# A change to a kernel

A Trainium2 kernel in Tile. Each change is traced through the code before it is run; then its result is given, and at the end why.

## The inputs

From the reference program:

~~~python
D_MODEL = 1024
BATCH = 1
SEQ = 1024
DEPTH = 2
N_A_LAYERS = DEPTH // 2
N_B_LAYERS = DEPTH - N_A_LAYERS
SSM_GROUP = 16
SSM_GROUPS = D_MODEL // SSM_GROUP
SSM_STATE = 64
DT_MIN = 0.001
DT_MAX = 0.1
HEAD_DIM = 64
HEADS_PER_GROUP = D_MODEL // HEAD_DIM
DILATED_GROUPS = ((128, 1), (512, 4), (2048, 16))
N_DIL = len(DILATED_GROUPS)
BAND = DILATED_GROUPS[0][0] // DILATED_GROUPS[0][1]
MAX_DIL = max(d for _, d in DILATED_GROUPS)
ATT_WIDTH = N_DIL * HEADS_PER_GROUP * HEAD_DIM
MERGED_WIDTH = HEADS_PER_GROUP * HEAD_DIM
NEG_BIG = -1e30
REL_BUCKETS = 32
REL_MAX_DIST = 2048
D_FF = 2816
CONV_WIDTH = 3
DN_ALPHA = (2.0 * DEPTH) ** 0.25
DN_BETA = (8.0 * DEPTH) ** -0.25
LN_EPS = 1e-5
kernel_name = 'yoco_s5_dilated_attn_deepnorm_trunk'
~~~

The reference program's inputs, by name, type and shape:

~~~text
x: float32 [1, 1024, 1024]
s5_lam_re: float32 [1, 64, 64]
s5_lam_im: float32 [1, 64, 64]
s5_log_dt: float32 [1, 64]
s5_b_re: float32 [1, 64, 64, 16]
s5_b_im: float32 [1, 64, 64, 16]
s5_c_re: float32 [1, 64, 16, 64]
s5_c_im: float32 [1, 64, 16, 64]
s5_d: float32 [1, 64, 16]
s5_w_glu: float32 [1, 1024, 1024]
s5_b_glu: float32 [1, 1024]
s5_w_out: float32 [1, 1024, 1024]
attn_w_kv: float32 [1024, 6144]
attn_w_q: float32 [1, 1024, 3072]
attn_w_out: float32 [1, 1024, 1024]
rel_bias: float32 [32, 48]
ffn_w_up: float32 [2, 1024, 5632]
ffn_conv_w: float32 [2, 3, 5632]
ffn_conv_b: float32 [2, 5632]
ffn_w_down: float32 [2, 2816, 1024]
ln_gain: float32 [2, 2, 1024]
ln_bias: float32 [2, 2, 1024]
~~~

## The kernel

This version passes the check below. Parts that the changes do not touch are left out, as marked.

~~~python
import math
from contextlib import ExitStack
import numpy as np
import concourse.bass as bass
import concourse.tile as tile
from concourse import mybir
from concourse.bass import ds, ts
F32 = mybir.dt.float32
F32R = mybir.dt.float32r
I32 = mybir.dt.int32
AF = mybir.ActivationFunctionType
ALU = mybir.AluOpType
AX = mybir.AxisListType
PSUM = bass.MemoryType.PSUM
DRAM = bass.MemoryType.DRAM
P = 128
D = 1024
T = 1024
KT = 8
DFF = 2816
NF = DFF // P
ALPHA = (2.0 * 2) ** 0.25
# ... lines 23 to 25 left out
        self.net, self.pool, self.bufs = net, pool, bufs
    def tile(self, shape, dt, tag, name=None):
        bufs = self.bufs[tag] if tag in self.bufs else self.bufs["other"]
        return self.pool.tile(shape, dt, tag=tag, name=self.net.nm(name or tag), bufs=bufs)
class Net:
# ... lines 31 to 34 left out
    def pool(self, name, ctx=None, space=None, **bufs):
        kw = {} if space is None else {"space": space}
        p = (ctx or self.ctx).enter_context(self.tc.tile_pool(name=name, bufs=1, **kw))
        return Pool(self, p, bufs)
    def nm(self, s):
        self.n += 1
        return f"{s}_{self.n}"
    def persistent(self):
        nc, tc = self.nc, self.tc
        self.cp = self.pool("cp", other=1)
        self.ident = self.cp.tile([P, P], F32, "ident")
        self.lnT = self.cp.tile([P, 4, 2, KT], F32, "lnT")
        self.small = self.pool("small", other=3, fac=8)
    def load_persistent(self):
        self.nc.sync.dma_start(self.ident[:], self.a["ident"])
        self.nc.sync.dma_start(self.lnT[:], self.a["lnT"])
    def weight_pools(self, nw, nraw):
        self.rawp = self.pool("rawp", raw=nraw)
        self.wp = self.pool("wp", w=nw)
    def wload(self, src, pool=None, tag="w"):
        nc = self.nc
        pool = pool or self.wp
        raw = self.rawp.tile([P, D], F32, "raw", "raw")
        nc.sync.dma_start(raw[:], src)
        hi = pool.tile([P, D], F32R, tag, "wh")
        lo = pool.tile([P, D], F32R, tag, "wl")
        self.split(raw[:], hi[:], lo[:])
        return hi, lo
    def split(self, x, hi, lo, eng=None):
        nc = self.nc
        nc.scalar.copy(hi, x)
        (eng or nc.vector).tensor_tensor(out=lo, in0=x, in1=hi.bitcast(F32), op=ALU.subtract)
    def mm3(self, out, lh, ll, rh, rl, first, last):
        nc = self.nc
        nc.tensor.matmul(out, lh, rh, start=first, stop=False)
        nc.tensor.matmul(out, lh, rl, start=False, stop=False)
        nc.tensor.matmul(out, ll, rh, start=False, stop=last)
    def alloc_T(self, pool, name):
        return [[None] * 2 for _ in range(KT)]
    def type1(self, ps, w, xT, halves=(0, 1)):
        wh = w[0][:].rearrange("p (k c) -> p k c", k=KT)
        wl = w[1][:].rearrange("p (k c) -> p k c", k=KT)
        for hf in halves:
            o = ps[:, hf * 512 : hf * 512 + 512]
            for k in range(KT):
                x = xT[k][hf]
                self.mm3(o, wh[:, k, :], wl[:, k, :], x[:, 0, :], x[:, 1, :], k == 0, k == KT - 1)
    def ln_stats(self, acc):
        nc, sp = self.nc, self.small
        st = sp.tile([P, 2, 6], F32, "st")
        for h in range(2):
            nc.vector.bn_stats(out=st[:, h, :], in_=acc[:, h * 512 : h * 512 + 512])
# ... lines 87 to 100 left out
    def ln_apply(self, acc):
        mv, r = self.ln_stats(acc)
        self.nc.vector.tensor_scalar(
            out=acc[:], in0=acc[:], scalar1=mv[:, 0:1], scalar2=r[:], op0=ALU.subtract, op1=ALU.mult
        )
    def ln_affine(self, acc, gb, eng):
        eng.tensor_tensor(out=acc[:], in0=acc[:], in1=gb[0][:], op=ALU.mult)
        eng.tensor_tensor(out=acc[:], in0=acc[:], in1=gb[1][:], op=ALU.add)
    def ln_final(self, acc, gb, tt):
        nc = self.nc
        mv, r = self.ln_stats(acc)
        nc.vector.scalar_tensor_tensor(
            out=acc[:], in0=acc[:], scalar=mv[:, 0:1], in1=gb[0][:], op0=ALU.subtract, op1=ALU.mult
        )
        if tt < 6:
            nc.scalar.mul(acc[:], acc[:], r[:])
            nc.gpsimd.tensor_tensor(out=acc[:], in0=acc[:], in1=gb[1][:], op=ALU.add)
        else:
            nc.vector.scalar_tensor_tensor(
                out=acc[:], in0=acc[:], scalar=r[:], in1=gb[1][:], op0=ALU.mult, op1=ALU.add
            )
    def load_gb(self, pool, i, tag="x"):
        r = []
        for j in range(2):
            t = pool.tile([P, D], F32, tag, "gb")
            self.nc.sync.dma_start(t[:], self.a["ln"][i, j : j + 1, :].broadcast_to([P, D]))
            r.append(t)
# ... lines 128 to 226 stand in the diff
    oh = np.zeros((64, NG, LB), np.float32)
    for g, dil in enumerate((1, 4, 16)):
        for j in range(LB):
            d = 255 - j
            if g < 2:
                ok, dist = 0 <= d <= 128, d * dil
            else:
                ok, dist = d >= 0 and d % 4 == 0, d * 4
            if ok:
                oh[t5_bucket(dist), g, j] = 1.0
            else:
                oh[32, g, j] = 1.0
    return oh
def t5_bucket(dist):
    exact = 16
    if dist < exact:
        return int(dist)
    dd = np.float32(max(dist, 1))
    large = exact + int(np.array(np.log(dd / exact) / math.log(2048 / exact) * (32 - exact)).astype(np.int64))
    return min(large, 31)
def attn_bias_rows(net, pool, ps1):
    nc, a = net.nc, net.a
# ... lines 249 to 253 left out
    net.brow = net.dp.tile([NG, 16, LB], F32, name="brow")
    for g in range(NG):
        raw = pool.tile([P, 2, 512], F32, "s", "oh")
        nc.sync.dma_start(raw[0:64, 0, 0:LB], a["onehot"][:, g])
        ps = ps1.tile([P, 512], F32, "t", "bps")
        nc.tensor.matmul(ps[0:32, 0:LB], rb[:, g, :], raw[0:64, 0, 0:LB], start=True, stop=True)
        nc.scalar.copy(raw[0:16, 1, 0:LB], ps[0:16, 0:LB])
        nc.sync.dma_start(net.brow[g], raw[0:16, 1, 0:LB])
def attn_bias(net):
    net.bscr = []
    for g in range(NG):
        scr = net.dp.tile([16, P, LB], F32, name=f"bscr{g}")
        net.nc.gpsimd.dma_start(scr[:], net.brow[g].unsqueeze(1).broadcast_to([16, P, LB]))
        net.bscr.append(scr)
def skew(scr, h0, q0, qstep, nq):
    ap = scr[:]
    off = ap.offset + h0 * P * LB + q0 * (LB - 1) + 127
    return bass.AP(ap.tensor, off, [[qstep * (LB - 1), nq], [P * LB, 2], [1, 256]])
def tok_cols(xh, g, j):
    if g == 0:
        q = (j % 4) * P
        return slice(q, q + P)
    return slice(j // 2, 512, 4)
def tile_half(g, j):
    return j // 4 if g == 0 else j % 2
def value_tile(net, blk, j, hT, ws, ps, st):
    nc, g = net.nc, blk // 2
    hf = tile_half(g, j)
    for k in range(KT):
        x = hT[k][hf]
        cols = tok_cols(x, g, j)
        wh, wl = (w[:, (k % 2) * 512 : (k % 2) * 512 + 512] for w in ws[k // 2])
        net.mm3(ps, x[:, 0, cols], x[:, 1, cols], wh, wl, k == 0, k == KT - 1)
    (nc.scalar.copy if j % 2 else nc.vector.tensor_copy)(st.rearrange("p a b -> p (a b)"), ps)
    h0 = 4 * (blk % 2)
    nc.sync.dma_start(net.vscr[g, h0 : h0 + 4, :, j, :].rearrange("h p c -> p h c"), st)
def values_first(net, hT, pool):
    net.vscr = net.dp.tile([NG, 8, P, 8, P], F32, name="vscr")
    ws = [net.wload(net.a["w_v"][0, i], **({"pool": pool, "tag": "x"} if i > 1 else {})) for i in range(4)]
    for j in range(4):
        ps = net.psp.tile([P, T], F32, "mm", "v0")
        st = pool.tile([P, 8, P], F32, "x", "vs")
        value_tile(net, 0, j, hT, ws, ps[:, 0:512], st[:, 0:4])
    return ws[:2]
def attention(net, hT, ap, ws):
    nc = net.nc
    net.evn = 0
    for blk in range(2 * NG):
        if blk:
            ws = [net.wload(net.a["w_v"][blk, i], **({"pool": ap, "tag": "q"} if i < 3 else {})) for i in range(4)]
        else:
            ws = ws + [net.wload(net.a["w_v"][0, i], pool=ap, tag="q") for i in (2, 3)]
        for j in range(8) if blk else range(4, 8):
            ps = net.psA.tile([P, 512], F32, "mm", "v")
            st = ap.tile([P, 4, P], F32, "pt", "vs")
            value_tile(net, blk, j, hT, ws, ps[:], st[:])
    net.oscr = net.dp.tile([8, P, T], F32, name="oscr")
    nxt = Pair(net, 0, hT, ap)
    nxt.proj(0)
    for hp in range(8):
# ... lines 314 to 318 left out
        if hp < 7:
            nxt = Pair(net, hp + 1, hT, ap)
            nxt.proj(0)
        oT = pair.output()
    row = [[net.xp.tile([P, 2, 512], F32R, "x", "gT") for k in range(KT)] for _ in range(2)]
    for k in range(KT):
        if k < 7:
            raw = net.rawp.tile([P, T], F32, "raw", "oraw")
            nc.sync.dma_start(raw[:], net.oscr[k])
        else:
            raw = oT
        for hf in range(2):
            x = row[hf][k]
            net.split(raw[:, hf * 512 : hf * 512 + 512], x[:, 0, :], x[:, 1, :], nc.gpsimd if k < 7 else nc.vector)
    return [[row[hf][k] for hf in range(2)] for k in range(KT)]
def proj(net, w, hT, g, isq, ap):
    nc = net.nc
    wh = w[0][:].rearrange("p (k c) -> p k c", k=KT)
    wl = w[1][:].rearrange("p (k c) -> p k c", k=KT)
    X = [ap.tile([P, T], F32R, "q", "qs") for _ in range(2)]
    kl = None if isq else [ap.tile([P, T], F32R, "q", "kl") for _ in range(2)]
    for hf in range(2):
        sl = slice(hf * 512, hf * 512 + 512)
        ps = net.psA.tile([P, 512], F32, "mm", "qk")
        for k in range(KT):
            x = hT[k][hf]
            net.mm3(ps[:], wh[:, k, :], wl[:, k, :], x[:, 0, :], x[:, 1, :], k == 0, k == KT - 1)
        hi, lo = (ap.tile([P, 512], F32R, "qt", n) for n in ("qh", "ql"))
        def view(t, src):
            if g == 0 and not isq:
                return t
            if g == 0:
                return t.rearrange("p (n i r) -> p n r i" if src else "p (n r i) -> p n r i", n=4, r=4)
            return t.rearrange("p (q r) -> p r q" if src else "p (r q) -> p r q", r=4)
        i, h_, l_ = view(ps[:], True), view(hi[:], False), view(lo[:], False)
        if isq:
            nc.scalar.copy(h_, i)
            nc.vector.tensor_tensor(out=l_, in0=i, in1=h_.bitcast(F32), op=ALU.subtract)
        else:
            nc.scalar.mul(h_, i, 0.125)
            nc.vector.scalar_tensor_tensor(
                out=l_, in0=i, scalar=0.125, in1=h_.bitcast(F32), op0=ALU.mult, op1=ALU.subtract
            )
        for h in range(2):
            r = slice(64 * h, 64 * h + 64)
            for c in range(2):
                o = slice(64 * c, 64 * c + 64)
                if isq:
                    nc.sync.dma_start(X[h][o, sl].bitcast(F32), (lo if c else hi)[r].bitcast(F32))
                else:
                    nc.sync.dma_start(X[h][o, sl].bitcast(F32), hi[r].bitcast(F32))
                    nc.sync.dma_start(kl[h][o, sl].bitcast(F32), lo[r].bitcast(F32))
    return X, kl
class Pair:
    def __init__(self, net, hp, hT, ap):
        nc = net.nc
        self.net, self.hp, self.hT, self.ap = net, hp, hT, ap
# ... lines 376 to 381 left out
    def proj(self, g):
        net, hp = self.net, self.hp
        self.qk[g] = [
            proj(net, net.wload(net.a[w][hp, g]), self.hT, g, w == "w_q", self.ap) for w in ("w_q", "w_k")
        ]
    def scores(self, g):
        net, nc, ap, sp, bt = self.net, self.net.nc, self.ap, self.net.asp, self.bt
        if g == 0:
            self.p1 = [ap.tile([P, 8, 256], F32, "p1", "p1") for _ in range(2)]
            self.p4 = [ap.tile([P, 4, 768], F32, "p4", "p4") for _ in range(2)]
# ... lines 392 to 394 left out
        p1, p4, st1, mg = self.p1, self.p4, self.st1, self.mg
        q, k = self.qk[g]
        def ttr(out, s, b, m):
            nc.vector.tensor_tensor_reduce(
                out=out, in0=s, in1=b, scale=1.0, scalar=-3.0e38, op0=ALU.add, op1=ALU.max, accum_out=m
# ... lines 400 to 408 left out
        for h in range(2):
            if g == 0:
                for j in range(4):
                    ps = net.psS.tile([P, 512], F32, "s", "s")
                    for t in range(2):
                        n = 2 * j + t
                        lo = 128 if n == 0 else 0
                        o = ps[:, 256 * t + lo : 256 * t + 256]
                        smm(o, h, slice(n * P, n * P + P), slice((n - 1) * P + lo, n * P + P))
                    for t in range(2):
                        n = 2 * j + t
                        lo = 128 if n == 0 else 0
                        ttr(p1[h][:, n, lo:], ps[:, 256 * t + lo : 256 * t + 256], bt[:, 0, h, lo:], st1[:, h, 0, n : n + 1])
                nm = sp.tile([P, 8], F32, "nm1", "nm1")
                nc.vector.tensor_scalar(out=nm[:], in0=st1[:, h, 0], scalar1=-1.0, scalar2=None, op0=ALU.mult)
                for n in range(8):
                    x = p1[h][:, n, 128 if n == 0 else 0 :]
                    nc.scalar.activation(x, x, AF.Exp, bias=nm[:, n : n + 1], accum_out=st1[:, h, 1, n : n + 1])
            else:
                ps = net.psS.tile([P, 512], F32, "s", "s")
                for r in range(4):
                    sl = slice(r * P, r * P + P)
                    smm(ps[:, r * P : r * P + P], h, sl, sl)
                for r in range(4):
                    ttr(p4[h][:, r, (g - 1) * P : g * P], ps[:, r * P : r * P + P], bt[:, g, h, P:], mg[:, g - 1, h, 2 * r : 2 * r + 1])
                for j in range(2):
                    ps = net.psS.tile([P, 512], F32, "s", "s")
                    for t in range(2):
                        r = 2 * j + t
                        smm(ps[:, t * 256 : t * 256 + 256], h, slice(512 + r * P, 640 + r * P), r)
                    for t in range(2):
                        r = 2 * j + t
                        ttr(p4[h][:, r, g * 256 : g * 256 + 256], ps[:, t * 256 : t * 256 + 256], bt[:, g, h, :], mg[:, g - 1, h, 2 * r + 1 : 2 * r + 2])
                if g == 2 and self.hp == 7:
                    self.exps(h)
    def exps(self, h):
        nc, sp, p4, st4 = self.net.nc, self.net.asp, self.p4[h], self.st4[:, h]
# ... lines 446 to 448 left out
        for c, x in self.tiles4(h):
            nc.scalar.activation(x, x, AF.Exp, bias=nm[:, c : c + 1], accum_out=st4[:, 1, c : c + 1])
    def tiles4(self, h):
        p4 = self.p4[h]
        return [(2 * r + n, p4[:, r, 256:768] if n else p4[:, r, 0:256]) for r in range(4) for n in range(2)]
    def exchange(self, st, n, a, b):
        net, nc = self.net, self.net.nc
# ... lines 456 to 460 left out
        ps = net.psS.tile([P, 512], F32, "s", "x")
# ... lines 462 to 465 left out
    def softmax(self):
# ... lines 467 to 470 left out
        ps = self.exchange(st4[:].rearrange("p h s c -> p (h s c)"), 4, "r", "n")
        for r in range(4):
            R = slice(32 * r, 32 * r + 32)
# ... lines 474 to 478 left out
        for i, s in enumerate((st1, x)):
            nc.vector.tensor_tensor(out=e[:, i], in0=s[:, :, 0], in1=M[:], op=ALU.subtract)
        nc.scalar.activation(e[:], e[:], AF.Exp)
        for i, s in enumerate((st1, x)):
# ... lines 483 to 488 left out
        ps = self.exchange(g[:].rearrange("p h c -> p (h c)"), 2, "n", "a")
        f1 = t([2, 8], "f1")
        nc.vector.tensor_tensor(out=f1[:], in0=e[:, 0], in1=M[:], op=ALU.mult)
        for a in range(4):
            A = slice(32 * a, 32 * a + 32)
            nc.vector.tensor_copy(
                f4[A].rearrange("p h (r n) -> p h r n", r=4), ps[A, :, :, :, a]
# ... lines 496 to 507 left out
    def output(self):
        net, nc, ap, p1, p4 = self.net, self.net.nc, self.ap, self.p1, self.p4
# ... lines 510 to 518 left out
        def transposed(blocks):
            n = len(blocks) * P
            ps = net.psT.tile([P, 512], F32, "s", "t")
            for i, b in enumerate(blocks):
                nc.tensor.transpose(ps[:, i * P : i * P + P], b, net.ident[:])
            t = ap.tile([P, 512], F32, "pt", "pt")
            net.evn += 1
            (nc.scalar.copy if net.evn % 2 else nc.vector.tensor_copy)(t[:, :n], ps[:, :n])
            return t
        def pv(o, pieces):
# ... lines 529 to 534 left out
        for b0, b1 in ((0, 2), (4, 6), (1, 3), (5, 7)):
# ... lines 536 to 543 left out
            for i, b in enumerate((b0, b1)):
                v = V[0][:, b, :]
                c = i * 256
                st, last = b in (0, 4), b in (3, 7)
# ... lines 548 to 581 left out
    net.psA = net.pool("psA", ctx, PSUM, mm=2)
    net.psS = net.pool("psS", ctx, PSUM, s=4)
    net.psT = net.psS
    net.psO = net.pool("psO", ctx, PSUM, o=1)
    net.asp = net.pool("asp", ctx, eye4=1, mask4=1, bd=1, x1=1, y=1, g4=1, other=2)
    net.eye4 = net.asp.tile([P, P], F32, "eye4")
    net.mask4 = net.asp.tile([P, 4], F32, "mask4")
# ... lines 589 to 595 left out
def half_pi_parts():
    r, parts = math.pi / 2, []
    for _ in range(3):
# ... lines 599 to 603 left out
class S5:
    def __init__(self, net, sp, cs, psv, ps1):
        self.net, self.nc = net, net.nc
# ... lines 607 to 609 left out
    def ts(self, x, s1, op0, s2=None, op1=None, e=None):
# ... lines 611 to 615 left out
    def tt(self, x, y, op, e=None):
        o = self.t()
        (e or self.nc.vector).tensor_tensor(out=o[:], in0=x[:], in1=y[:], op=op)
        return o
# ... lines 620 to 628 left out
        return self.ts(self.ts(x, s, ALU.mult, MAGIC, ALU.add, e), MAGIC, ALU.subtract, e=e)
# ... lines 630 to 640 left out
    def together(*gens):
        res, left = [None] * len(gens), list(enumerate(gens))
# ... lines 643 to 672 left out
    def g_sincos(self, th):
# ... lines 674 to 696 left out
        s1 = self.stt(na, 1.0, ALU.add, s, ALU.mult); yield
        s2 = self.tt(s, sq, ALU.mult); yield
        c1 = self.stt(na, 1.0, ALU.add, c, ALU.mult); yield
        c2 = self.tt(c, sq, ALU.mult); yield
# ... lines 701 to 727 left out
    def load_params(self):
# ... lines 729 to 733 left out
        raw = self.s("braw")
# ... lines 735 to 743 left out
    def params(self):
        net, nc, cs = self.net, self.nc, self.cs
        ld, lr, li = self.par
# ... lines 747 to 769 left out
        self.tmp[e2] = [rt[:, i] for i in range(2)]
# ... lines 771 to 781 left out
        self.co, _ = self.together(self.g_coeff(sn, cn, mag, lr, li, rd), self.g_powers(self.pw, 4, e))
        self.npi = cs.tile([P, 32, 9], F32, "npi")
        nc.scalar.mul(self.npi[:], self.pw[:, 1], -1.0)
        self.raw, self.bb = self.bb, [cs.tile([P, 32, 16], F32, f"nb{n}") for n in "ri"]
        self.inputs(0, 8)
    def inputs(self, m0, m1):
        e, ms, sh = self.nc.vector, slice(m0, m1), [P, m1 - m0, 16]
        t = [x[:, : 16 * sh[1]].rearrange("p (m c) -> p m c", c=16) for x in self.big[0]]
        raw, nb = [x[:, ms] for x in self.raw], [x[:, ms] for x in self.bb]
# ... lines 791 to 820 left out
    def g_cmul(self, o, x, y, t, eng, conj=False):
        e = eng.tensor_tensor
        sh = [P, 2] + list(x.shape[2:])
        yr, yi = ((y[:, 0], y[:, 1]) if not isinstance(y, list) else y)
        e(out=t[0], in0=x, in1=yr.unsqueeze(1).broadcast_to(sh), op=ALU.mult); yield
        e(out=t[1], in0=x, in1=yi.unsqueeze(1).broadcast_to(sh), op=ALU.mult); yield
        e(out=o[:, 0], in0=t[0][:, 0], in1=t[1][:, 1], op=ALU.add if conj else ALU.subtract); yield
        e(out=o[:, 1], in0=t[0][:, 1], in1=t[1][:, 0], op=ALU.subtract if conj else ALU.add); yield
    def g_cmulp(self, o, x, y, t, eng):
# ... lines 830 to 832 left out
        e(out=o[0], in0=t[0], in1=t[1], op=ALU.subtract); yield
# ... lines 834 to 845 left out
    def st_c0(self, j):
        S, ps_ = self.S[j], slice(4 * j, 4 * j + 4)
        S["W3"] = [self.sp.tile([P, 4, 9, 16], F32, "w3") for _ in range(2)]
        bz = self.bz[j % 2]
        for i in range(2):
            self.nc.scalar.copy(S["W3"][i][:, :, 0], self.cc[i][:, ps_, :])
            for g in range(2):
                s = slice(64 * g, 64 * g + 64)
                self.nc.scalar.copy(bz[s, i, :, g, :], self.bb[i][s, 4 * j : 4 * j + 4, :])
    def st_w3(self, j, eng):
        ps_ = slice(4 * j, 4 * j + 4)
        pk = [self.pw[:, i, ps_, 1:].unsqueeze(3).broadcast_to([P, 4, 8, 16]) for i in range(2)]
        ck = [w[:, ps_, :].unsqueeze(2).broadcast_to([P, 4, 8, 16]) for w in self.cc]
        t3 = self.big[0 if eng is self.nc.vector else 1]
        t3 = [t[:, :512].rearrange("p (m k c) -> p m k c", m=4, k=8) for t in t3]
        self.cmulp([w[:, :, 1:] for w in self.S[j]["W3"]], ck, pk, t3, eng)
    def st_ra(self, j, eng):
        S, ps_ = self.S[j], slice(4 * j, 4 * j + 4)
# ... lines 864 to 866 left out
        t = self.big[0 if eng is self.nc.vector else 1]
# ... lines 868 to 870 left out
    def st_rq(self, j):
        S = self.S[j]
# ... lines 873 to 877 left out
    def st_rb(self, j, eng):
        S, q = self.S[j], self.S[j]["q"]
        r = S["R"][:].rearrange("p i (m a c) -> p i m a c", m=4, a=2)
        eng.tensor_tensor(out=r[:, 0, :, 1], in0=q[:, 0, 0], in1=q[:, 1, 1], op=ALU.subtract)
        eng.tensor_tensor(out=r[:, 1, :, 1], in0=q[:, 0, 1], in1=q[:, 1, 0], op=ALU.add)
    def st_r8(self, j):
        nc, ps_ = self.nc, slice(4 * j, 4 * j + 4)
# ... lines 885 to 887 left out
        nc.scalar.copy(r8v[:, :, 1:], self.r8[:, ps_].unsqueeze(2).broadcast_to([P, 4, P - 1]))
        self.S[j]["r8"] = r8
    def st_wt(self, j):
        net, nc, ps_, S = self.net, self.nc, slice(4 * j, 4 * j + 4), self.S[j]
# ... lines 892 to 894 left out
        x = [[None, None] for _ in range(2)]
# ... lines 896 to 901 left out
    def st_w1(self, j):
        net, nc, S = self.net, self.nc, self.S[j]
        x = S["wt"]
        W1 = self.s("W1")
        for i in range(2):
            ps = self.ps1.tile([P, 512], F32, "t", "w1")
            for m in range(4):
                for n in range(2):
                    nc.tensor.matmul(
                        ps[:, m * P : m * P + P], x[i][n][:, m * P : m * P + P],
                        (self.neg if n and not i else net.ident)[:], start=(n == 0), stop=(n == 1),
                    )
            nc.scalar.copy(W1[:, i], ps[:])
        S["W1"] = W1
    def st_w2(self, j):
        nc, S = self.nc, self.S[j]
        ps = self.ps1.tile([P, 512], F32, "t", "mr")
# ... lines 919 to 926 left out
        nc.scalar.copy(ms[:], ps[:, 0:P])
# ... lines 928 to 940 left out
    def st_v(self, j):
        S = self.S[j]
        ps = self.psv.tile([P, 2, 512], F32, "v")
# ... lines 944 to 964 left out
    def st_y(self, j):
        nc, S = self.nc, self.S[j]
        Y = self.sp.tile([P, 1024], F32, "Y")
        ps = self.psv.tile([P, 2, 512], F32, "v", "y")
        for q in range(4):
# ... lines 970 to 974 left out
            for i in range(2):
                for h in range(2):
                    r = slice(64 * h, 64 * h + 64)
# ... lines 978 to 988 left out
    def st_t(self, j):
        net, nc, S = self.net, self.nc, self.S[j]
        S["o"] = [self.xp.tile([P, 2, 512], F32R, "x", "yT") for _ in range(2)]
        S["p"] = []
        for b in range(2):
            ps = self.ps1.tile([P, 512], F32, "t", "yt")
            for q in range(4):
                t = 4 * b + q
                nc.tensor.transpose(ps[:, q * P : q * P + P], S["Y"][:, t * P : t * P + P], net.ident[:])
            S["p"].append(ps)
            for hf in range(2):
                hi, _, src = self.halves(S, b, hf)
                nc.scalar.copy(hi, src)
    def halves(self, S, b, hf):
        src = S["p"][b][:].rearrange("p (t c) -> p c t", t=4)[:, 64 * hf : 64 * hf + 64, :]
        x = S["o"][hf]
        hi, lo = (x[:, i, :].rearrange("p (c t) -> p c t", t=8)[:, :, 4 * b : 4 * b + 4] for i in range(2))
        return hi, lo, src
    def st_lo(self, j):
        S = self.S[j]
        for b in range(2):
            for hf in range(2):
                hi, lo, src = self.halves(S, b, hf)
                self.nc.vector.tensor_tensor(out=lo, in0=src, in1=hi.bitcast(F32), op=ALU.subtract)
    def run(self, xp, hT):
        nc, tc = self.nc, self.net.tc
        self.xp = xp
        self.S = [{} for _ in range(8)]
        self.big = [[self.sp.tile([P, n], F32, f"tmp{e}{i}") for i in range(2)] for e, n in enumerate((1024, 512))]
        self.tmp = {nc.vector: [self.sp.tile([P, 1024], F32, "Y", "tmp2")[:] for _ in range(2)]}
        self.z = self.net.dp.tile([8 * P, 256], F32, name="z")
# ... lines 1020 to 1022 left out
        for j in range(8):
            hT[j] = self.S[j]["o"]
# ... lines 1025 to 1063 left out
            if n:
                self.st_wt(n)
                self.st_w1(n)
            if n:
                self.st_r8(n)
                self.st_rq(n)
                self.st_c0(n)
                self.st_w3(n, pool)
                self.st_rb(n, pool)
            if j:
                on(self.st_scan, j)
            on(self.st_lo, j - 2)
            on(self.st_y, j - 1)
            if j:
                on(self.st_v, j + 1)
            on(self.st_w2, j + 1)
def glu(net, yT, pool, gp):
    nc, a = net.nc, net.a
    bg = net.cp.tile([P, KT], F32, "bglu")
    nc.sync.dma_start(bg[:], a["b_glu"])
    gT = []
    for f in range(KT):
# ... lines 1086 to 1094 stand in the diff
            y = yT[f][hf]
            nc.vector.tensor_tensor(out=t[:, sl], in0=y[:, 0, :].bitcast(F32), in1=y[:, 1, :].bitcast(F32), op=ALU.add)
            nc.vector.tensor_tensor(out=t[:, sl], in0=t[:, sl], in1=s[:, sl], op=ALU.mult)
            g = gp.tile([P, 2, 512], F32R, "y", "gT")
            net.split(t[:, sl], g[:, 0, :], g[:, 1, :])
# ... lines 1100 to 1106 stand in the diff
        for tt in tts:
            accs.append(accp.tile([P, D], F32, "acc"))
            load(accs[tt], tt)
        pss = [net.psp.tile([P, D], F32, "mm", "wo") for _ in tts]
        for k in range(KT):
            wh, wl = net.wload(w[k])
            for tt, ps in zip(tts, pss):
                g, q = gT[k][tt // 4], tt % 4
                lh, ll = (g[:, i, q * P : q * P + P] for i in range(2))
                for h in range(2):
                    sl = slice(h * 512, h * 512 + 512)
                    net.mm3(ps[:, sl], lh, ll, wh[:, sl], wl[:, sl], k == 0, k == KT - 1)
        for tt, ps in zip(tts, pss):
            nc.vector.scalar_tensor_tensor(
# ... lines 1121 to 1126 stand in the diff
def program(tc, a, out):
    nc = tc.nc
    with ExitStack() as ctx:
        net = Net(tc, ctx, a, out)
        net.persistent()
        net.dp = ctx.enter_context(tc.tile_pool(name="dp", bufs=1, space=DRAM))
        xp = net.xp = net.pool("xp", x=16)
        yT = [[None, None] for _ in range(KT)]
        with ExitStack() as c:
            cs = net.pool("s5c", c, c32=31, other=1)
            sp = net.pool("s5", c, s=11, w3=8, w2=3, u=3, Y=2, ms=2, r8=2, rq=1, other=1)
            psv, ps1 = net.pool("psv", c, PSUM, v=2), net.pool("ps1", c, PSUM, t=4)
            s5 = S5(net, sp, cs, psv, ps1)
            s5.load_params()
            attn_bias_rows(net, sp, ps1)
            s5.run(xp, yT)
        net.weight_pools(4, 2)
        h1 = net.dp.tile([T, D], F32, name="h1")
        for l in range(2):
            if l == 1:
# ... lines 1147 to 1165 stand in the diff
                    else:
                        gb = net.load_gb(gp, 1, "y")
# ... lines 1168 to 1198 stand in the diff
def layout(i):
    g = lambda n: np.asarray(i[n])
    o = {}
    x = g("x")[0]
    o["x"] = x
    o["u"] = x.reshape(P, 8, 64, 16)[:, ::-1].transpose(1, 3, 2, 0).reshape(P, 64 * P)
    pl = lambda v: v.reshape(32, 2, 64).transpose(1, 2, 0).reshape(P, 32)
    o["lam_re"], o["lam_im"] = pl(g("s5_lam_re")[0]), pl(g("s5_lam_im")[0])
    o["log_dt"] = pl(np.broadcast_to(g("s5_log_dt")[0][:, None], (64, 64)))
    mat = lambda v: v.reshape(32, 2, 64, 16).transpose(1, 2, 0, 3).reshape(P, 32, 16)
    o["b_re"], o["b_im"] = mat(g("s5_b_re")[0]), mat(g("s5_b_im")[0])
    o["c_re"], o["c_im"] = (mat(g(n)[0].transpose(0, 2, 1)) for n in ("s5_c_re", "s5_c_im"))
    o["d_skip"] = g("s5_d")[0].reshape(8, P).T
    o["b_glu"] = g("s5_b_glu")[0].reshape(KT, P).T
    o["w_glu"] = feature_tiles(g("s5_w_glu")[0])
    o["w_out0"] = g("s5_w_out")[0].reshape(KT, P, D)
    o["w_out1"] = g("attn_w_out")[0].reshape(KT, P, D)
    kv = g("attn_w_kv")
    qk = lambda w: feature_tiles(w).reshape(NG, 8, P, D).transpose(1, 0, 2, 3)
    o["w_q"], o["w_k"] = qk(g("attn_w_q")[0]), qk(kv[:, : NG * D])
    o["w_v"] = kv[:, NG * D :].reshape(4, 2, P, 6, 512).transpose(3, 0, 2, 1, 4).reshape(6, 4, P, D)
    o["rel_bias"] = g("rel_bias")
    o["w_up"] = np.stack([feature_tiles(w) for w in g("ffn_w_up")])
    o["w_down"] = g("ffn_w_down").reshape(2, NF, P, D)
    cw = np.concatenate([g("ffn_conv_w"), g("ffn_conv_b")[:, None]], axis=1)
    o["convT"] = cw.reshape(2, 4, 2 * NF, P).transpose(0, 3, 1, 2)
    ln = np.stack([g("ln_gain").reshape(4, D), g("ln_bias").reshape(4, D)], axis=1)
    o["ln"] = ln
    o["lnT"] = ln.reshape(4, 2, KT, P).transpose(3, 0, 1, 2)
    o["ident"] = np.eye(P, dtype=np.float32)
# ... lines 1229 to 1233 left out
def kernel(**inputs):
# ... lines 1235 to 1242 left out
    out = nc.dram_tensor("out", (T, D), F32, kind="ExternalOutput").ap()
# ... lines 1244 to 1246 left out
    return r.results[0]["out"].reshape(1, T, D)
~~~

## The check

Each version is built for the chip and then run in the instruction-level simulator with its race detector on. The run must end, and the outputs must be finite and agree with the reference within bounds. A version can fail by a data race, a semaphore race, a deadlock, NaN or inf, wrong values, a read of memory that it has not written, or a refusal by the build. The simulator fills memory that was never written with NaN and refuses most reads of bytes that still belong to an earlier tile. Tile gives a tile its slot at its first write; tiles of one tag take their slots in the order in which the code first writes them, while other ready work may be reordered; a deadlock over slots is found when the kernel is built.

## Change 1, to the kernel above

~~~diff
--- before.py
+++ after.py
@@ -128,99 +128,194 @@
         return r
     def to_T(self, accs, hf, li, xp, tmp):
         nc = self.nc
-        res = []
+        res, parts = [], []
         for k in range(KT):
-            ps = self.psp.tile([P, 512], F32, "tp")
-            for q in range(4):
-                nc.tensor.transpose(ps[:, q * P : q * P + P], accs[4 * hf + q][:, k * P : k * P + P], self.ident[:])
             x = xp.tile([P, 2, 512], F32R, "x", "hT")
             if k % 2 == 0:
-                two = tmp[0].tile([P, 2, 512], F32, tmp[1], "tmp")
+                two = tmp.tile([P, 2, 512], F32, "t", "tmp")
             t = two[:, k % 2, :]
-            gain, bias = (self.lnT[:, li, i, k : k + 1] for i in range(2))
-            if k % 2:
-                nc.vector.tensor_scalar(out=t, in0=ps[:], scalar1=gain, scalar2=bias, op0=ALU.mult, op1=ALU.add)
-            else:
-                nc.scalar.activation(t, ps[:], AF.Identity, bias=bias, scale=gain)
+            self.turn(accs, hf, li, k, t, k % 2)
             self.split(t, x[:, 0, :], x[:, 1, :])
             res.append(x)
-        return res
-    def ffn(self, l, accs, hT, xp, wd_pool, first_half, after):
+            parts.append(t)
+        return res, parts
+    def turn(self, accs, hf, li, k, t, on_vector):
         nc = self.nc
-        CH = 2
-        a = self.a
+        ps = self.psp.tile([P, 512], F32, self.tp)
+        for q in range(4):
+            nc.tensor.transpose(ps[:, q * P : q * P + P], accs[4 * hf + q][:, k * P : k * P + P], self.ident[:])
+        gain, bias = (self.lnT[:, li, i, k : k + 1] for i in range(2))
+        if on_vector:
+            nc.vector.tensor_scalar(out=t, in0=ps[:], scalar1=gain, scalar2=bias, op0=ALU.mult, op1=ALU.add)
+        else:
+            nc.scalar.activation(t, ps[:], AF.Identity, bias=bias, scale=gain)
+    def ffn(self, l, accs, half0, xp, tm, fp, accp, hres, after):
+        nc, a = self.nc, self.a
         cw = self.cp.tile([P, 4, 2 * NF], F32, "cw")
         nc.sync.dma_start(cw[:], a["convT"][l])
+        scr = self.dp.tile([NF, P, 2, T], F32, name=f"vs{l}")
+        self.up(l, accs, half0, cw, scr, xp, tm, fp, accp)
+        self.down(l, cw, scr, xp, tm, fp, accp, hres, after)
+    def up(self, l, accs, half0, cw, scr, xp, tm, fp, accp):
+        nc, a = self.nc, self.a
+        sub, add = ALU.subtract, ALU.add
+        tt = nc.vector.tensor_tensor
+        bank = lambda n: self.psp.tile([P, 512], F32, "s", n)
+        x0, b0 = half0
+        B11, B21 = x0[:4], x0[4:]
+        def product(o, w, x):
+            wh, wl = (v.rearrange("p (k c) -> p k c", k=4) for v in w)
+            for k in range(4):
+                self.mm3(o, wh[:, k], wl[:, k], x[k][:, 0, :], x[k][:, 1, :], k == 0, k == 3)
+        def values(f, raw=None):
+            raw = raw or self.load_raw(a["w_up"][l, f])
+            hi, lo = (self.wp.tile([P, D], F32R, "w", n) for n in ("wh", "wl"))
+            self.split(raw[:], hi[:], lo[:])
+            return [(hi[:, i * 512 : i * 512 + 512], lo[:, i * 512 : i * 512 + 512]) for i in range(2)]
+        def first_product(A):
+            o, u = bank("pa"), accp.tile([P, 2, 512], F32, "acc", "u")
+            product(o[:], A[0], B11)
+            nc.scalar.copy(u[:, 0], o[:])
+            return u
         early = {}
-        def start(ft, halves=(0, 1)):
-            w = self.wload(a["w_up"][l, ft])
-            ps = self.psp.tile([P, T], F32, "mm", "up")
-            self.type1(ps, w, hT, halves)
-            return w, ps
-        def up(f):
-            u = []
-            for s in range(2):
-                ft = f + s * NF
-                if ft in early:
-                    w, ps = early[ft]
-                    self.type1(ps, w, hT, (1,))
-                else:
-                    w, ps = start(ft)
-                t = xp.tile([P, T], F32, "x", "u")
-                tf = t[:]
-                nc.scalar.activation(
-                    tf, ps[:], AF.Identity, bias=cw[:, 3, ft : ft + 1], scale=cw[:, 0, ft : ft + 1]
+        for f in range(2):
+            A = values(f)
+            u, p2 = first_product(A), bank("p2")
+            product(p2[:], A[1], B21)
+            early[f] = A, u, p2
+        def part(pool, tag, x):
+            t = pool.tile([P, 2, 512], F32R, tag, "xc")
+            self.split(x, t[:, 0], t[:, 1])
+            return t
+        B22, T1, T2, T3, T4 = [], [], [], [], []
+        tmp = [fp.tile([P, 1028], F32, "ws", "b12") for _ in range(4)]
+        b12, b22 = ([tmp[i + j // 2][:, j % 2 * 512 : j % 2 * 512 + 512] for j in range(4)] for i in (0, 2))
+        for j in range(4):
+            self.turn(accs, 1, 2 * l, j, b12[j], j % 2)
+            tt(out=b0[j], in0=b12[j], in1=b0[j], op=sub)
+            T1.append(part(xp, "x", b0[j]))
+        for j in range(4):
+            self.turn(accs, 1, 2 * l, 4 + j, b22[j], j % 2)
+            B22.append(part(xp, "x", b22[j]))
+            tt(out=b12[j], in0=b22[j], in1=b12[j], op=sub)
+            T3.append(part(fp, "xc", b12[j]))
+            tt(out=b22[j], in0=b0[j], in1=b22[j], op=sub)
+            T2.append(part(fp, "xc", b22[j]))
+            tt(out=b0[4 + j], in0=b0[4 + j], in1=b22[j], op=add)
+            T4.append(part(fp, "xc", b0[4 + j]))
+        for f in range(NF):
+            rv, rg = self.load_raw(a["w_up"][l, f]), self.load_raw(a["w_up"][l, f + NF])
+            v1, v2, g1, g2 = rv[:, :512], rv[:, 512:], rg[:, :512], rg[:, 512:]
+            s = [tm.tile([P, 2, 512], F32, "t", "s") for _ in range(2)]
+            s1, s2, s3, s4 = (s[i][:, j] for i in range(2) for j in range(2))
+            def piece(x):
+                t = fp.tile([P, 1028], F32R, "ws", "wc")
+                self.split(x, t[:, :512], t[:, 512:1024])
+                return t[:, :512], t[:, 512:1024]
+            if f in early:
+                A, u, p2 = early[f]
+            else:
+                A, p2 = values(f, rv), None
+                u = first_product(A)
+            yv, yg = (accp.tile([P, T], F32, "acc", n) for n in ("yv", "yg"))
+            p1, u2, u3, w = u[:, 0], u[:, 1], yg[:, :512], yv[:, 512:]
+            p3, p4, p5, p6, p7 = (bank(f"p{i}") for i in range(3, 8))
+            tt(out=s1, in0=g1, in1=g2, op=add)
+            tt(out=s2, in0=s1, in1=v1, op=add)
+            product(p6[:], piece(s2), T2)
+            tt(out=u2, in0=p6[:], in1=p1, op=add)
+            tt(out=s3, in0=v1, in1=g1, op=add)
+            product(p7[:], piece(s3), T3)
+            tt(out=u3, in0=p7[:], in1=u2, op=add)
+            product(p5[:], piece(s1), T1)
+            tt(out=yg[:, 512:], in0=p5[:], in1=u3, op=sub)
+            tt(out=w, in0=u2, in1=p5[:], op=sub)
+            if p2 is None:
+                p2 = bank("p2")
+                product(p2[:], A[1], B21)
+            tt(out=yv[:, :512], in0=p2[:], in1=p1, op=add)
+            product(p4[:], piece(g2), T4)
+            tt(out=yg[:, :512], in0=p4[:], in1=u3, op=sub)
+            tt(out=s4, in0=s2, in1=v2, op=add)
+            product(p3[:], piece(s4), B22)
+            tt(out=w, in0=p3[:], in1=w, op=add)
+            nc.sync.dma_start(scr[f, :, 0, :], yv[:])
+            ft = f + NF
+            t = accp.tile([P, T], F32, "acc", "cv")
+            nc.scalar.activation(t[:], yg[:], AF.Identity, bias=cw[:, 3, ft : ft + 1], scale=cw[:, 0, ft : ft + 1])
+            for d in (1, 2):
+                nc.vector.scalar_tensor_tensor(
+                    out=t[:, d:], in0=yg[:, : T - d], scalar=cw[:, d, ft : ft + 1], in1=t[:, d:],
+                    op0=ALU.mult, op1=ALU.add,
                 )
+            nc.scalar.activation(t[:], t[:], AF.Silu)
+            nc.sync.dma_start(scr[f, :, 1, :], t[:])
+    def load_raw(self, src):
+        raw = self.rawp.tile([P, D], F32, "raw", "raw")
+        self.nc.sync.dma_start(raw[:], src)
+        return raw
+    def down(self, l, cw, scr, xp, tm, fp, accp, hres, after):
+        nc, a = self.nc, self.a
+        gb = self.load_gb(fp, 2 * l, "xc")
+        W = []
+        LAST = 4
+        for hf in range(2):
+            c0 = hf * 512
+            tts = range(4 * hf, 4 * hf + 4)
+            accs, ps = [], []
+            for t in tts:
+                acc = accp.tile([P, D], F32, "acc", "acc")
+                nc.sync.dma_start(acc[:], hres[t * P : t * P + P, :])
+                self.ln_affine(acc, gb, nc.gpsimd)
+                accs.append(acc)
+                ps.append([self.psp.tile([P, 512], F32, "s", "dn") for _ in range(2)])
+            def mms(i, f, w, x):
+                ah, al = (x[:, j, i * P : i * P + P] for j in range(2))
+                for (l_, wi) in ((ah, 0), (ah, 1), (al, 0)):
+                    for h in range(2):
+                        nc.tensor.matmul(
+                            ps[i][h][:], l_, w[wi][:, h * 512 : h * 512 + 512],
+                            start=(f == 0 and l_ is ah and wi == 0), stop=(f == NF - 1 and l_ is al),
+                        )
+            def finish(i):
+                for h in range(2):
+                    y = accs[i][:, h * 512 : h * 512 + 512]
+                    nc.vector.scalar_tensor_tensor(
+                        out=y, in0=y, scalar=ALPHA, in1=ps[i][h][:], op0=ALU.mult, op1=ALU.add
+                    )
+                after(tts[i], accs[i])
+            kept = []
+            for f in range(NF):
+                if not hf:
+                    W.append(xp.tile([P, D], F32, "x", "wd") if f < 16 else fp.tile([P, D], F32, "xc", "wd"))
+                    nc.sync.dma_start(W[f][:], a["w_down"][l, f])
+                vs = fp.tile([P, 1028], F32, "ws", "vs")
+                m = 2 * hf
+                nc.sync.dma_start(vs[:, 2 - m : 514], scr[f, :, 0, c0 - m : c0 + 512])
+                nc.sync.dma_start(vs[:, 514:1026], scr[f, :, 1, c0 : c0 + 512])
+                late = hf and f >= NF - LAST
+                w = [(xp if late else self.wp).tile([P, D], F32R, "x" if late else "w", n) for n in ("wh", "wl")]
+                self.split(W[f][:], w[0][:], w[1][:])
+                x = (fp if late else tm).tile([P, 2, 512], F32R, "xc" if late else "t", "ax")
+                t = tm.tile([P, D], F32, "t", "cv")[:, :512]
+                nc.scalar.activation(t, vs[:, 2:514], AF.Identity, bias=cw[:, 3, f : f + 1], scale=cw[:, 0, f : f + 1])
                 for d in (1, 2):
+                    o = 0 if hf else d
                     nc.vector.scalar_tensor_tensor(
-                        out=tf[:, d:], in0=ps[:, : T - d], scalar=cw[:, d, ft : ft + 1], in1=tf[:, d:],
+                        out=t[:, o:], in0=vs[:, 2 + o - d : 514 - d], scalar=cw[:, d, f : f + 1], in1=t[:, o:],
                         op0=ALU.mult, op1=ALU.add,
                     )
-                u.append(t)
-            vf, gf = u[0][:], u[1][:]
-            nc.scalar.activation(gf, gf, AF.Silu)
-            nc.vector.tensor_tensor(out=vf, in0=vf, in1=gf, op=ALU.mult)
-            hi = xp.tile([P, T], F32R, "x", "ah")
-            lo = xp.tile([P, T], F32R, "x", "al")
-            self.split(vf, hi[:], lo[:])
-            return hi, lo
-        def load_down(c, pool, tag):
-            return [self.wload(a["w_down"][l, f], pool=pool, tag=tag) for f in c]
-        def down(ws, aT, first, last):
-            for tt in range(8):
-                ps = self.psp.tile([P, D], F32, "mm", "dn")
-                sl = slice(tt * P, tt * P + P)
-                for i, (w, x) in enumerate(zip(ws, aT)):
-                    ah, al = x[0][:, sl], x[1][:, sl]
-                    for (l_, wi) in ((ah, 0), (ah, 1), (al, 0)):
-                        for h in range(2):
-                            nc.tensor.matmul(
-                                ps[:, h * 512 : h * 512 + 512], l_, w[wi][:, h * 512 : h * 512 + 512],
-                                start=(i == 0 and l_ is ah and wi == 0),
-                                stop=(i == len(ws) - 1 and l_ is al),
-                            )
-                if first:
-                    nc.vector.scalar_tensor_tensor(
-                        out=accs[tt][:], in0=accs[tt][:], scalar=ALPHA, in1=ps[:], op0=ALU.mult, op1=ALU.add
-                    )
+                nc.vector.tensor_tensor(out=t, in0=t, in1=vs[:, 514:1026], op=ALU.mult)
+                self.split(t, x[:, 0], x[:, 1])
+                if late:
+                    kept.append((f, w, x))
                 else:
-                    nc.vector.tensor_tensor(out=accs[tt][:], in0=accs[tt][:], in1=ps[:], op=ALU.add)
-                if last:
-                    after(tt)
-        for ft in (0, NF, 1):
-            early[ft] = start(ft, (0,))
-        first_half()
-        prev = None
-        nch = NF // CH
-        for i in range(nch):
-            c = list(range(i * CH, i * CH + CH))
-            aT = [up(f) for f in c]
-            if i == nch - 1:
-                ws = load_down(prev[0], wd_pool, "wd") + load_down(c, self.xp, "x")
-                down(ws, prev[1] + aT, first=False, last=True)
-            elif prev:
-                down(load_down(prev[0], wd_pool, "wd"), prev[1], first=(i == 1), last=False)
-            prev = (c, aT)
+                    for i in range(4):
+                        mms(i, f, w, x)
+            for i in range(4):
+                for k in kept:
+                    mms(i, *k)
+                finish(i)
 NG = 3
 LB = 384
 def bias_onehot():
@@ -1086,9 +1181,9 @@
         w = net.wload(a["w_glu"][f])
         ps = net.psp.tile([P, T], F32, "mm", "z")
         net.type1(ps, w, yT)
-        s = pool.tile([P, T], F32, "sig")
+        s = pool.tile([P, T], F32, "t", "sig")
         nc.scalar.activation(s[:], ps[:], AF.Sigmoid, bias=bg[:, f : f + 1])
-        t = pool.tile([P, T], F32, "sig", "gy")
+        t = pool.tile([P, T], F32, "t", "gy")
         row = []
         for hf in range(2):
             sl = slice(hf * 512, hf * 512 + 512)
@@ -1100,7 +1195,7 @@
             row.append(g)
         gT.append(row)
     return gT
-def out_proj(net, w, gT, load, accp, middle):
+def out_proj(net, w, gT, load, accp, hres, middle):
     nc = net.nc
     accs = []
     for tts in ((0, 1, 2), (3, 4, 5), (6, 7)):
@@ -1121,6 +1216,7 @@
                 out=accs[tt][:], in0=accs[tt][:], scalar=ALPHA, in1=ps[:], op0=ALU.mult, op1=ALU.add
             )
             net.ln_apply(accs[tt])
+            nc.sync.dma_start(hres[tt * P : tt * P + P, :], accs[tt][:])
         if 3 in tts:
             middle(accs)
     return accs
@@ -1147,19 +1243,16 @@
                 with ExitStack() as c:
                     gT = attention(net, hT, setup(net, c), V0)
             with ExitStack() as c:
-                net.psp = net.pool(f"ps{l}", c, PSUM, mm=3, tp=2)
-                accp = net.pool(f"acc{l}", c, acc=8)
-                hT = [[None, None] for _ in range(KT)]
-                def transposed(hf, li, tmp):
-                    for k, t in enumerate(net.to_T(accs, hf, li, xp, tmp)):
-                        hT[k][hf] = t
+                accp, tm = net.pool(f"acc{l}", c, acc=8), net.pool(f"tm{l}", c, t=4)
+                hres = net.dp.tile([T, D], F32, name=f"hres{l}")
+                half0 = []
                 with ExitStack() as c2:
-                    gp = net.pool(f"g{l}", c2, y=16, sig=2)
+                    net.psp, net.tp = net.pool(f"ps{l}", c2, PSUM, mm=3, tp=2), "tp"
+                    gp = net.pool(f"g{l}", c2, y=16)
                     def middle(accs):
-                        for k, t in enumerate(net.to_T(accs, 0, 2 * l, xp, (gp, "sig"))):
-                            hT[k][0] = t
+                        half0.extend(net.to_T(accs, 0, 2 * l, xp, tm))
                     if l == 0:
-                        gT = glu(net, yT, gp, gp)
+                        gT = glu(net, yT, tm, gp)
                         attn_bias(net)
                         def load(acc, tt):
                             nc.sync.dma_start(acc[:], a["x"][tt * P : tt * P + P, :])
@@ -1168,31 +1261,32 @@
                         def load(acc, tt):
                             nc.sync.dma_start(acc[:], h1[tt * P : tt * P + P, :])
                             net.ln_affine(acc, gb, nc.gpsimd)
-                    accs = out_proj(net, a["w_out0" if l == 0 else "w_out1"], gT, load, accp, middle)
+                    accs = out_proj(net, a["w_out0" if l == 0 else "w_out1"], gT, load, accp, hres, middle)
                 with ExitStack() as c2:
-                    fp = net.pool(f"f{l}", c2, x=14, wd=4)
-                    def first_half():
-                        if True:
-                            transposed(1, 2 * l, (fp, "x"))
-                        gb = net.load_gb(fp, 2 * l)
-                        for acc in accs:
-                            net.ln_affine(acc, gb, nc.gpsimd)
-                    def after(tt):
+                    net.psp, net.tp = net.pool(f"pf{l}", c2, PSUM, s=8), "s"
+                    fp = net.pool(f"f{l}", c2, xc=12, ws=5)
+                    done, early = [], []
+                    def after(tt, acc):
+                        done.append(acc)
                         if l == 0:
-                            net.ln_apply(accs[tt])
-                            nc.sync.dma_start(h1[tt * P : tt * P + P, :], accs[tt][:])
+                            net.ln_apply(acc)
+                            nc.sync.dma_start(h1[tt * P : tt * P + P, :], acc[:])
+                            if tt == 4:
+                                early.extend(net.to_T(done, 0, 1, xp, tm)[0])
                             return
                         if tt == 0:
-                            after.gb = net.load_gb(fp, 3)
-                        net.ln_final(accs[tt], after.gb, tt)
-                        nc.sync.dma_start(out[tt * P : tt * P + P, :], accs[tt][:])
-                    net.ffn(l, accs, hT, fp, fp, first_half, after)
-                    if l == 0:
-                        hT = [[None, None] for _ in range(KT)]
-                        transposed(0, 1, (fp, "x"))
+                            after.gb = net.load_gb(fp, 3, "xc")
+                        net.ln_final(acc, after.gb, tt)
+                        nc.sync.dma_start(out[tt * P : tt * P + P, :], acc[:])
+                    net.ffn(l, accs, half0, xp, tm, fp, accp, hres, after)
+                if l == 0:
+                    with ExitStack() as c2:
+                        net.psp, net.tp = net.pool("pv", c2, PSUM, mm=3, tp=2), "tp"
+                        fp = net.pool("fv", c2, x=14)
+                        hT = [[x, None] for x in early]
                         V0 = values_first(net, hT, fp)
-                        if True:
-                            transposed(1, 1, (fp, "x"))
+                        for k, t in enumerate(net.to_T(done, 1, 1, xp, tm)[0]):
+                            hT[k][1] = t
 def feature_tiles(w):
     k, n = w.shape
     return w.reshape(k // P, P, n // P, P).transpose(2, 1, 0, 3).reshape(n // P, P, k)
~~~

### Trace

1. Hunks in order.
- `to_T`/`turn`: temporaries under tag "t" of `tm`, PSUM tag `self.tp`; the fp32 `parts` are returned.
- `ffn`/`up`: DRAM `scr` [22,128,2,1024]; seven products per `f` on PSUM "s"; tags "acc", "w", "raw", "x", "xc", "ws", "t".
- `load_raw`/`down`: two token halves, 8 banks each, `W` in "x" and "xc", value conv from `vs`.
- `glu`: "sig" becomes "t".
- `out_proj`: argument `hres`, one DMA per `tt` after `ln_apply`.
- `program`: pools `tm` t=4, `ps{l}`, `pf{l}` s=8, `f{l}` xc=12 ws=5, `pv`, `fv` x=14; `after` calls `to_T` at `tt == 4`.

2. Do the seven products give the four blocks? `v1,g1` are columns 0:512, that is k 0..3; `B11 = x0[:4]`, `B21 = x0[4:]`; `b12`, `b22` are half 1. The code forms T1 = B12−B11, T3 = B22−B12, T2 = T1−B22, T4 = B21+T2. `B22` and `T3` are taken before `b22[j]` is overwritten.
- u3 = p7+p6+p1. The v1 term is (B22−B12)+T2+B11 = 0, the g1 term is −B11, the g2 term is T2.
- `yg[:, 512:]` = p5−u3: g1 gives B12−B11+B11 = B12; g2 gives T1−T2 = B22.
- `yg[:, :512]` = p4−u3 = g2·B21+g1·B11. It is written after `yg[:, 512:]` has read `u3`.
- w = u2−p5: v1 gives B12−B22, g1 and g2 give −B22. Adding s4·B22 leaves v1·B12+v2·B22.
- `yv[:, :512]` = p2+p1 = v2·B21+v1·B11.
The plus signs in `s2`, `s3`, `s4` are balanced by the subtractions; all four blocks match.

3. Operands. Each `tt` in the loop has at most one PSUM input (`p2`..`p7`); `p1`, `u2`, `u3`, `w` are SBUF. The Trainium skill, "PSUM — Partial Sum Buffer", allows VectorE one PSUM tensor input, so these are legal. `ln_affine` on GpSimd touches `acc` and `gb`, both SBUF. Every matmul operand is an F32R tile written by `split`, and each output is 512 fp32 columns, one bank.

4. Conv indices in `down`. hf=0: m=0, `vs[:, 2:514]` takes tokens 0:512. With o=d, `in0` is `vs[:, 2:514-d]`, length 512−d, the length of `t[:, d:]`; columns 0:2 are unwritten and unread. hf=1: m=2, `vs[:, 0:514]` takes tokens 510:1024; d=2 reads `vs[:, 0:512]`, d=1 reads `vs[:, 1:513]`, so token 512 sees 510 and 511. The gate occupies 514:1026; columns 1026:1028 are never touched. The value uses `cw[.., f]` and the gate `cw[.., f+NF]`, the right pairing.

5. Writers before readers. `scr[f,:,0]` and `scr[f,:,1]` are written whole for f=0..21 in `up`, from `yv` (both halves written) and `t`. `hres` rows are written for tt=0..7 after `ln_apply`, and `down` then applies `gb` of index `2*l`, replacing the removed `first_half`. Both are pool tiles whose dependencies Tile tracks. `u[:, 1]` is written as `u2` before any read. `early` is filled at `tt == 4` from `done[0:4]`, and `values_first` with j=0..3, g=0 reads half 0 only. `done` has 8 entries when half 1 is turned.

6. Can tag "t" (4 slots) lock? `glu` holds two per `f`. `middle` takes four `two` tiles, all four slots, and they stay live as `b0`. Their last readers are the `T1`/`T2`/`T4` steps, which use "x", "xc", "ws" and PSUM only. The `s` tiles of f=0 come afterwards. In `down`, `x` and `t` take at most two per trip. No cycle arises.

7. Tag "acc" (8). `accs[0:4]` die after `middle` and their `hres` DMA, so the two early `u` make 4+2 = 6. `accs[4:8]` die in `turn`. Trip f=0 holds u0, u1, `yv`, `yg`, `t`: 5. In `down` for l=0, `done[0:4]` live until `tt == 4` beside four new ones: exactly 8, and nothing else asks for the tag.

8. Tag "x" of `xp` (16). For l=1, `gT` half 0 dies after tt=3, which frees 8 for `x0`; half 1 dies at the end of `out_proj`. `up` holds 8+4+4 = 16. `W[0..15]` take the slots as `up` finishes and are held until hf=1. At hf=1, f=18..21 add 8 `w` tiles, when `W[0..15]` are already split. `to_T` at `tt == 4` adds 8: 16. The half-1 `to_T` follows the death of `kept`. The peak equals the count, never above.

9. Tag "xc" (12). `T2,T3,T4` fill 12. `gb` waits for slots that the f=21 products free, and those products need nothing from `down`. Then 2+6 = 8, and 10 with `after.gb` for l=1. At the late trips `gb`, `W[16]`, `W[17]` are dead: 2+4+4 = 10 at most. Tag "ws": four `tmp` die before the first `piece`. Tag "w": the early `A` die after their two products. Tag "raw": `rv`, `rg` fill both slots; `rg` is freed after `piece(g2)`, `rv` at `s4`.

10. PSUM "s" (8 banks). Two early `p2` are held, leaving 6 for `turn` and trip 0. In `down`, f=0 opens all 8 banks, each with `start` on its first matmul and one group per bank, so no group clears another's bits. `stop` falls at f=21, for hf=1 through `kept`. The `turn` at `tt == 4` needs a bank; `finish(0)` has just read two. `ps{l}` and `pv` are 3×2+2 = 8 banks and are never open beside `pf{l}`.

11. SBUF per partition in the FFN phase. xp 65536, raw 8192, w 16384, acc 32768, t 16384, xc 49152, ws 5×4128 = 20640 (4112 padded to 32): 209056. `cp`: 512+256+704+32 and 384 for `rb` = 1888, giving 210944. The Trainium skill, "SBUF — State Buffer", gives about 208 KiB usable, so about 1,900 bytes remain. `small` holds `st` at 3×64 = 192; its other tiles are in lines left out. The `out_proj` phase is 204800+1888 and the `fv` phase 196608+1888. The printed tiles fit.

12. Removed blocks. `start`, `load_down` and `first_half` held no manual waits; the new neighbours on VectorE are same-engine read-after-write pairs on tracked tiles, and all SBUF inputs start at partition 0. `raw or ...` depends on the tile's truth value, which the printed lines do not show.

13. Weighing. The algebra, the conv halo and every slot count close. The tightest point is the margin of about 1,900 bytes, a possible build refusal; next are the exact fits on "x" and "acc", which the build would report as deadlock; last is the extra rounding from summed operands, at fp32 level through the hi/lo split. The riskiest new access is `vs[:, 2 + o - d : 514 - d]`, closed by `o = 0 if hf else d` together with the load into `vs[:, 2 - m : 514]`. The version is expected to pass.

Verdict before the run: it passes the check (chance of passing: 77 in 100).

### Result

The version passed the check. It also gave the right result on a Trainium2 chip.

## Why change 1 passed

A near version deadlocked:

~~~text
DeadlockException: Deadlock detected!
Tile cw_3075_18485 (needed by I-18486, InstDMACopy from kernel.py::155) is waiting for a slot of tag 'cw' of pool 'cp' (bufs=1); all of that tag's slots are held by cw_539_3098.
Tile raw_1408_8338 (needed by I-8339, InstDMACopy from kernel.py::58) is waiting for a slot of tag 'raw' of pool 'rawp' (bufs=2); all of that tag's slots are held by raw_1402_8326, raw_1405_8332.
Tile vs_1269_7498 (needed by I-7499, InstDMACopy from kernel.py::294) is waiting for a slot of tag 'ws' of pool 'f0' (bufs=5); all of that tag's slots are held by vs_1244_7303, vs_1249_7342, vs_1254_7381, vs_1259_7420, vs_1264_7459.
[cut]
~~~

From that version to this one:

~~~diff
--- before.py
+++ after.py
@@ -298,5 +298,5 @@
                 self.split(W[f][:], w[0][:], w[1][:])
                 x = (fp if late else tm).tile([P, 2, 512], F32R, "xc" if late else "t", "ax")
-                t = accp.tile([P, D], F32, "acc", "cv")[:, :512]
+                t = tm.tile([P, D], F32, "t", "cv")[:, :512]
                 nc.scalar.activation(t, vs[:, 2:514], AF.Identity, bias=cw[:, 3, f : f + 1], scale=cw[:, 0, f : f + 1])
                 for d in (1, 2):
~~~

The tightest place is the slot count of tag "acc" (`acc=8`) in `down` for l=0. `after` runs `done.append(acc)`, so the four hf=0 accumulators stay live until `net.to_T(done, 0, 1, xp, tm)` at `tt == 4`. That call comes from `finish(0)` of hf=1, after the whole `f` loop. hf=1 first writes four more "acc" tiles: 4+4 = 8, every slot.

The line that keeps it right is `t = tm.tile([P, D], F32, "t", "cv")[:, :512]`. Tag "t" (4 slots) carries at most `x` and `t` per trip, both freed within the trip.

The near version had `accp.tile([P, D], F32, "acc", "cv")` there, a ninth tile at hf=1, f=0. Its slot needs a `done` tile released; that needs `finish(0)`, which needs the matmuls on `x`, which need `t`. hf=0 holds only four accumulators, so it has room.

The rule is the check's: slots are given at first write and a slot deadlock is found at build, so no program results. The printed message shows consequences. Five `vs` tiles hold all of 'ws', likely because their first reader writes `t`. `cw` of `l == 1` waits for `cw_539_3098`, which the same instruction reads. `raw` is likely backed up behind 'w'. The 'acc' entry is not printed, likely in the cut part.

The trace in hindsight. Step 7 decided it: "exactly 8, and nothing else asks for the tag" is the count the near version broke. Step 13 ranked the SBUF margin first and named the `vs` read as riskiest; the near run points to the "acc" fit, ranked second. Step 11 rested on left-out `small` tiles, step 12 on the unprinted truth value in `raw or ...`; the pass settles both, and the rounding doubt.

To carry over. When a change keeps tiles alive across loop halves through a list such as `done`, count that tag's live tiles up to the last deferred reader, and check that no tile which that reader depends on asks for the same tag once the count equals `bufs`.
